# A change to a kernel

A Trainium2 kernel in Tile for eight cores. Each change is traced through the code before it is run; then its result is given, and at the end why.

## The reference

~~~python
import jax, jax.numpy as jnp
from jax import lax
import numpy as np
D_MODEL = 1024
BATCH = 1
SEQ = 1024
DEPTH = 1
CHUNK = 64
PLE_DIM = 256
EPS = 1e-6
LRU_WIDTH = D_MODEL // 2
LRU_BLOCKS = 8
LRU_BLOCK = LRU_WIDTH // LRU_BLOCKS
CONV_WIDTH = 4
LRU_C = 8.0
N_Q_HEADS = 8
N_KV_HEADS = 2
HEAD_DIM = 64
Q_GROUP = N_Q_HEADS // N_KV_HEADS
WINDOW = 128
WINDOW_CHUNKS = WINDOW // CHUNK
ATTN_WIDTH = N_Q_HEADS * HEAD_DIM
KV_WIDTH = N_KV_HEADS * HEAD_DIM
MIX_WIDTH = LRU_WIDTH + ATTN_WIDTH
IN_WIDTH = 2 * LRU_WIDTH + ATTN_WIDTH + 2 * KV_WIDTH
D_FF = 4 * D_MODEL
NEG_INF = -1e30
kernel_name = "hymba_rglru_swa_sink_alibi_block"
def rmsnorm(x, g):
    xf = x.astype(jnp.float32)
    y = xf * lax.rsqrt(jnp.mean(xf * xf, axis=-1, keepdims=True) + EPS)
    return (y * g.astype(jnp.float32)).astype(x.dtype)
def causal_depthwise_conv(x, w, b):
    s = x.shape[1]
    xp = jnp.pad(x, ((0, 0), (CONV_WIDTH - 1, 0), (0, 0)))
    out = b
    for k in range(CONV_WIDTH):
        out = out + xp[:, k:k + s] * w[k]
    return out
def _lin_rec_combine(e1, e2):
    a1, b1 = e1
    a2, b2 = e2
    return a1 * a2, a2 * b1 + b2
def rg_lru(x, w_a, b_a, w_i, b_i, lam):
    bsz, s, _ = x.shape
    xb = x.reshape(bsz, s, LRU_BLOCKS, LRU_BLOCK)
    r = jax.nn.sigmoid((jnp.einsum('bsnc,ncd->bsnd', xb, w_a).reshape(bsz, s, LRU_WIDTH) + b_a).astype(jnp.float32))
    ig = jax.nn.sigmoid((jnp.einsum('bsnc,ncd->bsnd', xb, w_i).reshape(bsz, s, LRU_WIDTH) + b_i).astype(jnp.float32))
    log_a = LRU_C * r * jax.nn.log_sigmoid(lam.astype(jnp.float32))
    a = jnp.exp(log_a)
    mult = jnp.sqrt(-jnp.expm1(2.0 * log_a))
    bterm = mult * (ig * x.astype(jnp.float32))
    _, h = lax.associative_scan(_lin_rec_combine, (a, bterm), axis=1)
    return h.astype(x.dtype)
def alibi_slopes(n_heads):
    return jnp.power(2.0, -8.0 * jnp.arange(1, n_heads + 1, dtype=jnp.float32) / n_heads)
def chunk_window_attention(q, k, v, sinks):
    bsz, s = q.shape[:2]
    nc = s // CHUNK
    pad = (WINDOW_CHUNKS - 1) * CHUNK
    kw = WINDOW_CHUNKS * CHUNK
    qc = q.reshape(bsz, nc, CHUNK, N_KV_HEADS, Q_GROUP, HEAD_DIM)
    kp = jnp.pad(k, ((0, 0), (pad, 0), (0, 0), (0, 0))).reshape(bsz, nc + WINDOW_CHUNKS - 1, CHUNK, N_KV_HEADS, HEAD_DIM)
    vp = jnp.pad(v, ((0, 0), (pad, 0), (0, 0), (0, 0))).reshape(bsz, nc + WINDOW_CHUNKS - 1, CHUNK, N_KV_HEADS, HEAD_DIM)
    kb = jnp.concatenate([kp[:, w:w + nc] for w in range(WINDOW_CHUNKS)], axis=2)
    vb = jnp.concatenate([vp[:, w:w + nc] for w in range(WINDOW_CHUNKS)], axis=2)
    scores = jnp.einsum('bcqhgd,bckhd->bhgcqk', qc, kb,
                        preferred_element_type=jnp.float32) * (HEAD_DIM ** -0.5)
    qi = jnp.arange(CHUNK)
    kj = jnp.arange(kw)
    dist = jnp.abs(pad + qi[:, None] - kj[None, :]).astype(jnp.float32)
    slopes = alibi_slopes(N_Q_HEADS).reshape(N_KV_HEADS, Q_GROUP)
    bias = -slopes[:, :, None, None, None] * dist[None, None, None]
    key_pos = jnp.arange(nc)[:, None] * CHUNK - pad + kj[None, :]
    valid = (key_pos >= 0)[None, None, None, :, None, :]
    scores = jnp.where(valid, scores + bias[None], NEG_INF)
    sink = jnp.broadcast_to(sinks.astype(jnp.float32).reshape(1, N_KV_HEADS, Q_GROUP, 1, 1, 1),
                            scores.shape[:-1] + (1,))
    probs = jax.nn.softmax(jnp.concatenate([scores, sink], axis=-1), axis=-1)[..., :kw]
    out = jnp.einsum('bhgcqk,bckhd->bcqhgd', probs.astype(v.dtype), vb)
    return out.reshape(bsz, s, ATTN_WIDTH)
def setup_float32(seed: int = 0) -> dict:
    key = jax.random.key(0)
    ks = jax.random.split(key, 24)
    f32 = jnp.float32
    def nrm(k, shape, scale):
        return jax.random.normal(k, shape, f32) * scale
    def gain(k, shape):
        return 1.0 + 0.05 * jax.random.normal(k, shape, f32)
    a0 = jax.random.uniform(ks[10], (DEPTH, LRU_WIDTH), f32, 0.9, 0.999)
    base = a0 ** (1.0 / LRU_C)
    lam = jnp.log(base) - jnp.log1p(-base)
    return {
        "x": nrm(ks[0], (BATCH, SEQ, D_MODEL), 1.0),
        "p": nrm(ks[1], (DEPTH, BATCH, SEQ, PLE_DIM), 1.0),
        "g_mix": gain(ks[2], (DEPTH, D_MODEL)),
        "w_in": nrm(ks[3], (DEPTH, D_MODEL, IN_WIDTH), D_MODEL ** -0.5),
        "w_conv": nrm(ks[4], (DEPTH, CONV_WIDTH, LRU_WIDTH), CONV_WIDTH ** -0.5),
        "b_conv": nrm(ks[5], (DEPTH, LRU_WIDTH), 0.02),
        "w_lru_a": nrm(ks[6], (DEPTH, LRU_BLOCKS, LRU_BLOCK, LRU_BLOCK), LRU_BLOCK ** -0.5),
        "b_lru_a": nrm(ks[7], (DEPTH, LRU_WIDTH), 0.02),
        "w_lru_i": nrm(ks[8], (DEPTH, LRU_BLOCKS, LRU_BLOCK, LRU_BLOCK), LRU_BLOCK ** -0.5),
        "b_lru_i": nrm(ks[9], (DEPTH, LRU_WIDTH), 0.02),
        "lru_lambda": lam,
        "sinks": nrm(ks[11], (DEPTH, N_Q_HEADS), 0.5),
        "g_lru_out": gain(ks[12], (DEPTH, LRU_WIDTH)),
        "g_attn_out": gain(ks[13], (DEPTH, ATTN_WIDTH)),
        "w_out": nrm(ks[14], (DEPTH, MIX_WIDTH, D_MODEL), MIX_WIDTH ** -0.5),
        "g_ffn": gain(ks[15], (DEPTH, D_MODEL)),
        "w_ff1": nrm(ks[16], (DEPTH, D_MODEL, D_FF), D_MODEL ** -0.5),
        "w_ff2": nrm(ks[17], (DEPTH, D_FF, D_MODEL), D_FF ** -0.5),
        "g_ple": gain(ks[18], (DEPTH, D_MODEL)),
        "w_ple_gate": nrm(ks[19], (DEPTH, D_MODEL, D_MODEL), D_MODEL ** -0.5),
        "w_ple_proj": nrm(ks[20], (DEPTH, PLE_DIM, D_MODEL), PLE_DIM ** -0.5),
        "g_final": gain(ks[21], (D_MODEL,)),
    }
def reference_float32(x, p, g_mix, w_in, w_conv, b_conv, w_lru_a, b_lru_a, w_lru_i, b_lru_i,
              lru_lambda, sinks, g_lru_out, g_attn_out, w_out, g_ffn, w_ff1, w_ff2,
              g_ple, w_ple_gate, w_ple_proj, g_final):
    bsz, s, _ = x.shape
    o1 = LRU_WIDTH
    o2 = 2 * LRU_WIDTH
    o3 = o2 + ATTN_WIDTH
    o4 = o3 + KV_WIDTH
    for i in range(DEPTH):
        h = rmsnorm(x, g_mix[i])
        z = h @ w_in[i]
        lx, lg = z[..., :o1], z[..., o1:o2]
        q = z[..., o2:o3].reshape(bsz, s, N_Q_HEADS, HEAD_DIM)
        k = z[..., o3:o4].reshape(bsz, s, N_KV_HEADS, HEAD_DIM)
        v = z[..., o4:].reshape(bsz, s, N_KV_HEADS, HEAD_DIM)
        lx = causal_depthwise_conv(lx, w_conv[i], b_conv[i])
        y_lru = rg_lru(lx, w_lru_a[i], b_lru_a[i], w_lru_i[i], b_lru_i[i], lru_lambda[i])
        y_lru = rmsnorm(y_lru * jax.nn.gelu(lg), g_lru_out[i])
        y_att = rmsnorm(chunk_window_attention(q, k, v, sinks[i]), g_attn_out[i])
        x = x + jnp.concatenate([y_lru, y_att], axis=-1) @ w_out[i]
        h = rmsnorm(x, g_ffn[i])
        x = x + jnp.square(jax.nn.relu(h @ w_ff1[i])) @ w_ff2[i]
        gate = jax.nn.sigmoid(rmsnorm(x, g_ple[i]) @ w_ple_gate[i])
        x = x + gate * (p[i] @ w_ple_proj[i])
    return rmsnorm(x, g_final)
_drawn_inputs = setup_float32
def setup_float32(seed=0):
    import zlib
    import numpy as np
    out = dict(_drawn_inputs(seed))
    spreads = {}
    factors = {'b_lru_a': 21.369, 'b_lru_i': 8.0, 'g_ple': 25.929}
    for name, (base, spread) in spreads.items():
        noise = np.random.default_rng([zlib.crc32(name.encode()), seed]).standard_normal(out[name].shape)
        drawn = base * np.exp(spread * noise) if base else spread * noise
        out[name] = __import__('jax').numpy.asarray(drawn.astype(out[name].dtype))
    for name, factor in factors.items():
        out[name] = (out[name] * factor).astype(out[name].dtype)
    return out
def setup_inputs():
    return {k: jnp.asarray(v).astype(jnp.bfloat16) for k, v in setup_float32(0).items()}
def reference(**inputs):
    out = reference_float32(**{k: v.astype(jnp.float32) for k, v in inputs.items()})
    return jax.tree.map(lambda v: v.astype(jnp.bfloat16), out)
~~~

## The kernel

This version passes the check below. Parts that the changes do not touch are left out, as marked.

~~~python
import numpy as np
import ml_dtypes
import concourse.bass as bass
from concourse import mybir
from concourse.libnrt import PhysicalAddress, get_dma_mask_from_physical, logical_to_physical_core_id
from concourse.masks import make_identity
F32 = mybir.dt.float32
BF = mybir.dt.bfloat16
ALU = mybir.AluOpType
ACT = mybir.ActivationFunctionType
AX = mybir.AxisListType
POOL = mybir.EngineType.Pool
GROUPS = [list(range(8))]
EPS = 1e-6
# ... lines 15 to 38 left out
def kernel(tc, ins, outs):
    nc = tc.nc
    out = outs[0]
    V, S, G, T = nc.vector, nc.scalar, nc.gpsimd, nc.tensor
# ... lines 43 to 46 left out
    with tc.sbuf_pool(name="sb", bufs=1) as sb, tc.psum_pool(name="ps", bufs=8) as ps, \
            tc.sbuf_pool(name="rlp", bufs=2) as rlp, tc.manual_schedule(engines=HAND):
        def st(name, shape, dt=F32, tag=None):
            return sb.tile(shape, dt, name=name, tag=tag or name)
        def bank(name, dt=F32):
            n = 512 if dt == F32 else 1024
            return ps.tile([128, n], dt, name=name, tag="bank")
        def bc(v, n, m):
            return v.unsqueeze(2).to_broadcast([128, n, m])
        def v2(ap):
            return ap.rearrange("p (c t) -> p c t", c=2)
        def v4(ap):
            return ap.rearrange("p (c t) -> p c t", c=4)
        cg = st("cg", [64, 128])
# ... lines 61 to 63 left out
        x_in = ins["x"][0]
# ... lines 65 to 68 left out
        C = {}
        def consts(tile, eng, names):
            row = 0
            for nm, n in names:
                if nm == "w_conv":
                    s_ = ins[nm][0].rearrange("t (c p) -> (t c) p", p=128)
                else:
                    s_ = ins[nm][0].rearrange("(k p) -> k p", p=128)
                eng.dma_start(out=tile[row:row + n, :], in_=s_)
                C[nm] = (tile, row, n)
                row += n
            return row
        cA = st("cA", [32, 128], BF)
        cB = st("cB", [16, 128], BF)
        cC = st("cC", [24, 128], BF)
        ones = st("ones", [128, 128], BF)
        V.memset(ones[:], 1.0)
        identf = st("identf", [128, 128])
        identb = st("identb", [128, 128], BF)
        identz = st("identz", [128, 512], BF)
        make_identity(nc, identf[:])
        G.tensor_copy(identb[:], identf[:])
        G.tensor_copy(identz[:, 0:128], identf[:])
        nB = consts(cB, G, (("lru_lambda", 4),))
        brow = st("brow", [1, 2, 512], BF)
        G.dma_start(out=brow[:, 0, :], in_=ins["b_lru_a"][0:1, :])
        G.dma_start(out=brow[:, 1, :], in_=ins["b_lru_i"][0:1, :])
        S.activation(ev[3][:].rearrange("p r f -> p (r f)").rearrange("p (a f) -> p a f", f=128), ones[:].unsqueeze(1).to_broadcast([128, 14, 128]), ACT.Copy, scale=0.0)
        nA = consts(cA, S, (("g_mix", 8), ("w_conv", 16), ("b_conv", 4)))
        wga = st("wga", [128, 4, 64], BF)
        wgi = st("wgi", [128, 4, 64], BF)
        S.dma_start(out=wga[:], in_=ins["w_lru_a"][0].rearrange("(c h) i o -> (h i) c o", h=2))
        S.dma_start(out=wgi[:], in_=ins["w_lru_i"][0].rearrange("(c h) i o -> (h i) c o", h=2))
        sink = st("sink", [128, 8], BF)
        biast = st("biast", [128, 1024], BF)
        rk = st("rk", [128, 16])
        w_in_d = ins["w_in"][0].rearrange("(k p) n -> p k n", p=128)
        w_lx = st("w_lx", [128, 8, 512], BF)
        w_q = st("w_q", [128, 8, 512], BF)
        w_kv = st("w_kv", [128, 8, 256], BF)
# ... lines 109 to 127 stand in the diff
        bda = st("bda", [128, 4, 128], BF)
        bdi = st("bdi", [128, 4, 128], BF)
        V.memset(bda[:], 0.0)
        V.memset(bdi[:], 0.0)
        onz = st("onz", [1, 512], BF)
        V.memset(onz[:, 128:512], 0.0)
        V.memset(onz[:, 0:128], 1.0)
        onesf = st("onesf", [128, 128])
        V.memset(onesf[:], 1.0)
        zer = st("zer", [128, 128])
        V.memset(zer[:], 0.0)
        for i in range(2):
            V.memset(ev[i][:], 0.0)
        G.memset(ev[2][:], 0.0)
        wrm = bank("wrm")
        def warm(n, rhs):
            for _ in range(n):
                T.matmul(wrm[:, 0:rhs.shape[-1]], identb[:], rhs, start=True, stop=True)
        warm(10, identz[:])
# ... lines 147 to 152 left out
        hT = st("hT", [128, 8, 192], BF)
        xn = st("xn", [128, 1024], BF)
        xnh = st("xnh", [64, 1024], BF)
        CC = {}
        def cv(nm):
            t_, a, n = C[nm]
            return CC[id(t_)][:, a:a + n]
        def rnorm(xt, np_, ss, r_):
            S.activation(junk[0:np_, 0:512], xt[:, 0:512], ACT.Square, accum_out=ss[:, 0:1])
            V.scalar_tensor_tensor(junk2[0:np_, :], xt[:, 512:1024], 1.0, xt[:, 512:1024], ALU.mult, ALU.mult, accum_out=ss[:, 1:2])
            V.tensor_scalar(r_[:], ss[:, 0:1], ss[:, 1:2], 1024 * EPS, ALU.add, ALU.add)
# ... lines 164 to 170 stand in the diff
        T.transpose(cps[:, 32:32 + nB], cB[0:nB, :], identb[0:nB, 0:nB])
        ccA = st("ccA", [128, 32])
        ccB = st("ccB", [128, 16])
        CC[id(cA)] = ccA
        CC[id(cB)] = ccB
        t0 = [bank("t0a", BF), bank("t0b", BF)]
        for k in range(8):
            T.transpose(t0[k // 4][:, 128 * (k % 4):128 * (k % 4) + 128], xn[:, 128 * k:128 * k + 128], identb[:])
        V.tensor_copy(ccA[:, 0:nA], cps[:, 0:nA])
        V.tensor_copy(ccB[:, 0:nB], cps[:, 32:32 + nB])
        V.tensor_scalar(xnh[:], xh[:], rh[:], 32.0, ALU.mult, ALU.mult)
# ... lines 182 to 193 stand in the diff
        la2 = st("la2", [128, 4])
        la3 = st("la3", [128, 4])
        c8h = st("c8h", [128, 4])
        dmy = st("dmy", [128, 1])
        epsb = st("epsb", [128, 1])
        diag = st("diag", [128, 16, 128], BF)
# ... lines 200 to 236 stand in the diff
                for c in range(2):
                    for k in range(8):
                        T.matmul(lxp[hh][:, 131 * c:131 * c + 131], w_lx[:, k, 128 * (2 * hh + c):128 * (2 * hh + c) + 128], hT[:, k, 61:192], start=(k == 0), stop=(k == 7))
# ... lines 240 to 274 stand in the diff
            aa = st("aa", [128, 4, 128])
            th = st("th", [128, 4, 128])
            q2 = st("q2", [128, 4, 128])
            w_a = st("w_a", [128, 4, 128])
            bt = st("bt", [128, 4, 128])
# ... lines 280 to 327 stand in the diff
                for j in range(4):
                    kk = kT if j // 2 == g else kTs
                    for c in range(2):
                        T.matmul(sk[g][64 * c:64 * c + 64, 128 * j:128 * j + 128], qT[64 * g:64 * g + 64, j, 64 * c:64 * c + 64],
                                 kk[64 * g:64 * g + 64, 64 * c:64 * c + 128], start=False, stop=True, skip_group_check=True)
            scores(0)
            for hh in range(2):
                V.tensor_tensor(bt[:, H[hh], :], bt[:, H[hh], :], w_a[:, H[hh], :], ALU.mult)
# ... lines 336 to 341 stand in the diff
            mx = st("mx", [128, 8])
            den = st("den", [128, 8])
            skf = st("skf", [128, 8])
            pr = st("pr", [128, 8, 128])
            prn = st("prn", [128, 8, 128], BF)
            sinkr = sink[:].rearrange("p (j r) -> p r j", r=2)
            GS = [slice(0, 4), slice(4, 8)]
            def rowmax(g):
                V.tensor_tensor(mx[:, GS[g]], mx[:, GS[g]], sinkr[:, g, :], ALU.max)
                V.tensor_tensor(skf[:, GS[g]], sinkr[:, g, :], mx[:, GS[g]], ALU.subtract)
                V.tensor_scalar(mx[:, GS[g]], mx[:, GS[g]], -1.0, None, ALU.mult)
            abT = st("abT", [8, 128])
            V.tensor_reduce(mx[:, GS[0]], v4(sk[0][:]), AX.X, ALU.max)
            V.tensor_copy(abT[:], abp[0:8, 0:128])
# ... lines 356 to 412 stand in the diff
            ob = bank("ob")
            ob3 = v4(ob[:])
            def ptrans(g):
                for h in range(4 * g, 4 * g + 4):
                    T.transpose(ptb[g][:, 128 * (h % 4):128 * (h % 4) + 128], prn[:, h, :], identb[:])
                S.activation(pT[:, GS[g], :], v4(ptb[g][:, 0:512]), ACT.Copy)
            def pv(g):
                for c in range(2):
                    for kv in range(2):
                        T.matmul(ob3[64 * g:64 * g + 64, 2 * kv:2 * kv + 2, 64 * c:64 * c + 64], vv[:, c, 64 * kv:64 * kv + 64],
                                 pT[:, 4 * g + 2 * kv:4 * g + 2 * kv + 2, 64 * c:64 * c + 64], start=True, stop=True, skip_group_check=True)
# ... lines 424 to 427 left out
            def ms_sum(name, sq):
                b = bank(name + "b")
                for j in range(4):
                    T.matmul(b[:, 0:1], sq[:, j, :], ones[:, 0:1], start=(j == 0), stop=(j == 3))
                c_ = st(name + "c", [128, 1])
                V.tensor_scalar(c_[:], b[:, 0:1], 1.0 / 512, EPS, ALU.mult, ALU.add)
                G.tensor_tensor(c_[:], c_[:], mhalf[:], ALU.pow)
                nrm[name] = c_
            def ms_bc(name):
                dg = st(name + "d", [128, 128], tag="dg")
                V.tensor_scalar(dg[:], identf[:], nrm[name][:], None, ALU.mult)
# ... lines 439 to 444 stand in the diff
            ptrans(1)
            x1p[:] = [bank("x1p%d" % i) for i in range(4)]
            for i in range(4):
                T.matmul(x1p[i][:, 0:256], xo[:, 256 * i:256 * i + 128], identz[:, 0:256], start=True, stop=False, skip_group_check=True)
            for m in range(1, 8, 2):
# ... lines 450 to 458 stand in the diff
            yan = st("yan", [128, 4, 128], BF, tag="sql")
            S.activation(sqa[:], ob3, ACT.Square)
            V.tensor_tensor(yag[:], ob3, bc(cv("g_attn_out"), 4, 128), ALU.mult)
            for k in range(2):
                for m in range(8):
                    T.matmul(x1c(m), wo_l[:, k, 128 * m:128 * m + 128], yln[:, k, :], start=False, stop=False, skip_group_check=True)
            ms_sum("s_a", sqa)
            for k in range(2, 4):
                for m in range(8):
                    T.matmul(x1c(m), wo_l[:, k, 128 * m:128 * m + 128], yln[:, k, :], start=False, stop=False, skip_group_check=True)
            s_a = ms_bc("s_a")
            for hh in range(2):
                V.tensor_tensor(yan[:, H[hh], :], yag[:, H[hh], :], s_a.unsqueeze(1).to_broadcast([128, 2, 128]), ALU.mult)
            for k in range(4):
                for m in range(8):
                    T.matmul(x1c(m), wo_a[:, k, 128 * m:128 * m + 128], yan[:, k, :], start=False, stop=(k == 3), skip_group_check=True)
            w2 = [st("w2_%d" % i, [128, 4, 1024], BF, tag=(None, None, "wo_l", "wo_a")[i]) for i in range(4)]
            w2_d = ins["w_ff2"][0].rearrange("(m p) n -> p m n", p=128)
            w_g = [st("w_g%d" % i, [128, 4, 1024], BF, tag=("w_lx", "w_lg")[i]) for i in range(2)]
            wg_d = ins["w_ple_gate"][0].rearrange("(k p) n -> p k n", p=128)
# ... lines 479 to 481 left out
            gf = cv("g_ffn")
            for i in range(4):
                if i % 2 == 0:
                    V.tensor_tensor(h2[:, 2 * i:2 * i + 2, :], v2(x1p[i][:, 0:256]), bc(gf[:, 2 * i:2 * i + 2], 2, 128), ALU.mult)
                else:
                    for m in range(2 * i, 2 * i + 2):
                        S.activation(h2[:, m, :], x1c(m), ACT.Copy, scale=gf[:, m:m + 1])
            def pair_send(dst, src, sem):
                for arm in tc.SwitchCoreId([POOL], n=128):
                    pa_ = PhysicalAddress.from_phys(arm.pa.phys ^ 1)
                    m = get_dma_mask_from_physical(arm.pa.phys, arm.pa.phys ^ 1)
# ... lines 493 to 507 stand in the diff
                late(w_g[i][0:1, 0, 0:1], w_g[i][:], wg_d[:, 4 * i:4 * i + 4, :])
            late(gfin[0:1, 0:1], gfin[:], gfin_d.to_broadcast([128, 1024]))
            for i in (1, 3, 0, 2):
                S.activation(sq1[:, 2 * i:2 * i + 2, :], v2(x1p[i][:, 0:256]), ACT.Square)
            for i in (0, 2, 1, 3):
                V.tensor_copy(x1T[:, 2 * i:2 * i + 2, :], v2(x1p[i][:, 0:256]))
            af = st("af", [128, 2, 16, 128], BF, tag="w_q")
            r2 = st("r2", [128, 128])
            def bc4(ap):
                return ap.unsqueeze(1).to_broadcast([128, 4, 128])
            def ff1(src, who):
                for m4 in range(4):
                    b = bank("f1")
                    for mm in range(4):
                        for k in range(8):
                            T.matmul(b[:, 128 * mm:128 * mm + 128], w1[m4][:, k, 128 * mm:128 * mm + 128], src[:, k, :], start=(k == 0), stop=(k == 7))
                    if who == 0 and m4 == 0:
                        rb = bank("rb")
                        for m in range(8):
                            T.matmul(rb[:, 0:128], ones[:], sq1[:, m, :], start=(m == 0), stop=(m == 7))
                        V.tensor_scalar(r2[:], rb[:, 0:128], 1.0 / 1024, EPS, ALU.mult, ALU.add)
                        V.reciprocal(r2[:], r2[:])
                    rl = rlp.tile([128, 4, 128], BF, name="rl")
                    S.activation(rl[:], v4(b[:]), ACT.Relu)
                    dst = af[:, who, 4 * m4:4 * m4 + 4, :]
                    if who:
                        V.tensor_tensor(dst, rl[:], rl[:], ALU.mult)
                    else:
                        rq = rlp.tile([128, 4, 128], F32, name="rq")
# ... lines 537 to 554 stand in the diff
            px = st("px", [128, 8, 128], BF, tag="q2")
            for hf in range(2):
                b = bank("fp")
                for mm in range(4):
                    ff2c(b[:, 128 * mm:128 * mm + 128], 4 * hf + mm, 1)
                S.activation(px[:, 4 * hf:4 * hf + 4, :], v4(b[:]), ACT.Copy)
            pair_send(pxr[:], px[:], s_px)
            S.activation(dmy[:], r2[:, 0:1], ACT.Tanh)
            base = st("base", [128, 8, 128], tag="pr")
            for hf in range(2):
                sl = slice(4 * hf, 4 * hf + 4)
                V.tensor_tensor(base[:, sl, :], pxr[:, sl, :], bc4(r2[:]), ALU.mult)
                V.tensor_tensor(base[:, sl, :], base[:, sl, :], x1T[:, sl, :], ALU.add)
            x2b = st("x2b", [128, 8, 128], BF, tag="la")
            h3 = st("h3", [128, 8, 128], BF, tag="bt")
            sq3 = st("sq3", [128, 8, 128], BF, tag="aa")
            gp = cv("g_ple")
            gt = st("gt", [128, 1024], tag="diag")
            x3 = st("x3", [128, 1024], tag="x1T")
            u2 = st("u2", [128, 1024], tag="w_pp")
            r3 = st("r3", [128, 1])
            t3 = [bank("t3a", BF), bank("t3b", BF)]
            b3 = bank("s3b")
            def post(m):
                T.matmul(b3[:, 0:1], sq3[:, m, :], ones[:, 0:1], start=(m == 0), stop=(m == 7))
                T.transpose(t3[m // 4][:, 128 * (m % 4):128 * (m % 4) + 128], x2b[:, m, :], identb[:])
            for m in range(8):
                b = bank("fo_")
                ff2c(b[:, 0:128], m, 0)
                V.tensor_tensor(x2b[:, m, :], b[:, 0:128], base[:, m, :], ALU.add)
                V.tensor_scalar(h3[:, m, :], x2b[:, m, :], gp[:, m:m + 1], None, ALU.mult)
                S.activation(sq3[:, m, :], x2b[:, m, :], ACT.Square)
                for j in ((), (), (), (), (0,), (1, 2), (3,), (4, 5))[m]:
                    post(j)
                if m == 6:
                    V.tensor_tensor(u2[:, 0:512], t3[0][:, 0:512], pp[:, 0:512], ALU.add)
            CS = [slice(0, 320), slice(320, 640), slice(640, 896), slice(896, 1024)]
            gbk = []
            for qq in range(4):
                b = bank("gb")
                n = CS[qq].stop - CS[qq].start
                for k in range(8):
                    if qq == 0 and k == 7:
                        post(6)
                        post(7)
                        V.tensor_scalar(r3[:], b3[:, 0:1], 1024 * EPS, 1.0 / 256, ALU.add, ALU.mult)
                        G.tensor_tensor(r3[:], r3[:], mhalf[:], ALU.pow)
                        V.tensor_tensor(u2[:, 512:1024], t3[1][:, 0:512], pp[:, 512:1024], ALU.add)
                    T.matmul(b[:, 0:n], h3[:, k, :], w_g[k // 4][:, k % 4, CS[qq]], start=(k == 0), stop=(k == 7))
                gbk.append(b[:, 0:n])
            fo = st("fo", [128, 1024], BF, tag="xn")
            x3g = st("x3g", [128, 512], tag="hl")
            s4 = st("s4", [128, 4])
            def tanh_(qq):
                S.activation(gt[:, CS[qq]], gbk[qq], ACT.Tanh, scale=r3[:])
            def mix(qq):
                sl = CS[qq]
                V.tensor_tensor(gt[:, sl], gt[:, sl], pp[:, sl], ALU.mult)
                V.tensor_tensor(x3[:, sl], gt[:, sl], u2[:, sl], ALU.add)
                if qq < 2:
                    s2 = slice(sl.start, min(sl.stop, 512))
                    G.tensor_tensor(x3g[:, s2], x3[:, s2], gfin[:, s2], ALU.mult)
            def ssq(qq):
                S.activation(junk[:, CS[qq]], x3[:, CS[qq]], ACT.Square, accum_out=s4[:, qq:qq + 1])
# ... lines 619 to 631 left out
            V.tensor_reduce(r4[:], s4[:], AX.X, ALU.add)
            V.tensor_scalar(r4[:], r4[:], 1024 * EPS, 1.0 / 1024, ALU.add, ALU.mult)
            G.tensor_tensor(r4[:], r4[:], mhalf[:], ALU.pow)
            S.activation(fo[:, 0:256], x3g[:, 0:256], ACT.Copy, scale=r4[:])
            V.scalar_tensor_tensor(fo[:, 512:768], x3[:, 512:768], r4[:], gfin[:, 512:768], ALU.mult, ALU.mult)
            S.activation(fo[:, 256:512], x3g[:, 256:512], ACT.Copy, scale=r4[:])
# ... lines 638 to 655 left out
~~~

## The check

Each version is built for the chip and then run in the instruction-level simulator with its race detector on. The run must end, and the outputs must be finite and agree with the reference within bounds. A version can fail by a data race, a semaphore race, a deadlock, NaN or inf, wrong values, a read of memory that it has not written, or a refusal by the build. The simulator fills memory that was never written with NaN and refuses most reads of bytes that still belong to an earlier tile. Tile gives a tile its slot at its first write; tiles of one tag take their slots in the order in which the code first writes them, while other ready work may be reordered; a deadlock over slots is found when the kernel is built.

## Change 1, to the kernel above

~~~diff
--- before.py
+++ after.py
@@ -109,19 +109,21 @@
         w_lg = st("w_lg", [128, 8, 512], BF)
         nc.sync.dma_start(out=w_lx[:], in_=w_in_d[:, :, 0:512])
         nc.sync.dma_start(out=rk[:], in_=rank_d[bass.ds(pid, 1), :, :].rearrange("o p f -> (o p) f"))
+        nc.sync.dma_start(out=w_kv[:], in_=w_in_d[:, :, 1536:1792])
+        nc.sync.dma_start(out=w_lg[:], in_=w_in_d[:, :, 512:1024])
+        nc.sync.dma_start(out=w_q[:], in_=w_in_d[:, :, 1024:1536])
         nc.sync.dma_start(out=biast[:], in_=bias_d[bass.ds(pid, 1), :, :].rearrange("o p f -> (o p) f"))
         nc.sync.dma_start(out=sink[:], in_=ins["sinks"][0:1, :].to_broadcast([128, 8]))
-        nc.sync.dma_start(out=w_q[:], in_=w_in_d[:, :, 1024:1536])
-        nc.sync.dma_start(out=w_kv[:], in_=w_in_d[:, :, 1536:1792])
-        nc.sync.dma_start(out=w_lg[:], in_=w_in_d[:, :, 512:1024])
+        nC = consts(cC, nc.sync, (("g_lru_out", 4), ("g_attn_out", 4), ("g_ffn", 8), ("g_ple", 8)))
+        p_in = st("p_in", [128, 256], BF)
+        w_pp = st("w_pp", [128, 2, 1024], BF)
+        nc.sync.dma_start(out=p_in[:], in_=ins["p"][0, 0])
+        nc.sync.dma_start(out=w_pp[:], in_=ins["w_ple_proj"][0].rearrange("(k p) n -> p k n", p=128))
         wo_a = st("wo_a", [128, 4, 1024], BF)
         wo_l = st("wo_l", [128, 4, 1024], BF)
         wo_d = ins["w_out"][0].rearrange("(k p) n -> p k n", p=128)
-        nc.sync.dma_start(out=wo_l[:], in_=wo_d[:, 0:4, :])
-        nc.sync.dma_start(out=wo_a[:], in_=wo_d[:, 4:8, :])
         w1 = [st("w1_%d" % i, [128, 8, 512], BF) for i in range(4)]
         w1_d = ins["w_ff1"][0].rearrange("(k p) n -> p k n", p=128)
-        nc.sync.dma_start(out=w1[0][:], in_=w1_d[:, :, 0:512])
         mhalf = st("mhalf", [128, 1])
         V.memset(mhalf[:], -0.5)
         V.memset(identz[:, 128:512], 0.0)
@@ -164,7 +166,6 @@
             G.tensor_tensor(r_[:], r_[:], mhalf[0:np_, :], ALU.pow)
         rnorm(xo, 128, ss0, r0)
         rnorm(xh, 64, ssh, rh)
-        nC = consts(cC, G, (("g_lru_out", 4), ("g_attn_out", 4), ("g_ffn", 8), ("g_ple", 8)))
         V.tensor_scalar(xn[:], xo[:], r0[:], 32.0, ALU.mult, ALU.mult)
         cps = bank("cps", BF)
         T.transpose(cps[:, 0:nA], cA[0:nA, :], identb[0:nA, 0:nA])
@@ -182,12 +183,19 @@
         t1 = bank("t1", BF)
         for k in range(8):
             T.transpose(t1[:, 64 * k:64 * k + 64], xnh[:, 128 * k:128 * k + 128], identb[0:64, 0:64])
-        warm(4, xn[:, 0:256])
+        gab = [bank("gab%d" % i) for i in range(2)]
+        H = [slice(0, 2), slice(2, 4)]
+        def gate(hh, w, c):
+            return gab[hh][:, 256 * w + 128 * c:256 * w + 128 * c + 128]
+        for hh in range(2):
+            for w in range(2):
+                for c in range(2):
+                    c4 = 2 * hh + c
+                    if w == 0 and c == 0:
+                        T.matmul(gab[hh][:], brow[0:1, w, 128 * c4:128 * c4 + 128], onz[:], start=True, stop=False, skip_group_check=True)
+                    else:
+                        T.matmul(gate(hh, w, c), brow[0:1, w, 128 * c4:128 * c4 + 128], ones[0:1, :], start=False, stop=False, skip_group_check=True)
         gm = cv("g_mix")
-        V.tensor_tensor(hT[:, 0:4, 64:192], v4(t0[0][:, 0:512]), bc(gm[:, 0:4], 4, 128), ALU.mult)
-        for k in range(4, 8):
-            S.activation(hT[:, k, 64:192], t0[1][:, 128 * (k - 4):128 * (k - 4) + 128], ACT.Copy, scale=gm[:, k:k + 1])
-        V.tensor_tensor(hT[:, :, 0:64], t1[:, 0:512].rearrange("p (k t) -> p k t", k=8), bc(gm, 8, 64), ALU.mult)
         lam = cv("lru_lambda")
         la0 = st("la0", [128, 4])
         la1 = st("la1", [128, 4])
@@ -200,37 +208,22 @@
         def mkdiag(c, eng):
             for t in range(4):
                 eng.tensor_scalar(diag[:, 4 * t + c, :], identb[:], cv("w_conv")[:, 4 * t + c:4 * t + c + 1], None, ALU.mult)
+        mkdiag(2, G)
+        mkdiag(3, G)
+        V.tensor_tensor(hT[:, 0:4, 64:192], v4(t0[0][:, 0:512]), bc(gm[:, 0:4], 4, 128), ALU.mult)
+        for k in range(4, 8):
+            S.activation(hT[:, k, 64:192], t0[1][:, 128 * (k - 4):128 * (k - 4) + 128], ACT.Copy, scale=gm[:, k:k + 1])
         V.tensor_scalar(la0[:], lam, -1.0, None, ALU.mult)
         V.tensor_tensor(la0[:], la0[:], lam, ALU.min)
+        V.tensor_tensor(hT[:, :, 0:64], t1[:, 0:512].rearrange("p (k t) -> p k t", k=8), bc(gm, 8, 64), ALU.mult)
         S.activation(la1[:], la0[:], ACT.Exp)
-        mkdiag(3, G)
+        S.activation(la3[:], la1[:], ACT.Ln, bias=onesf[:, 0:1])
+        S.activation(dmy[:], onesf[:, 0:1], ACT.Tanh)
         mkdiag(0, V)
-        V.tensor_scalar(la2[:], la1[:], 1.0, None, ALU.add)
-        S.activation(la3[:], la2[:], ACT.Ln)
-        V.tensor_scalar(la2[:], la2[:], -1.0, 1e-30, ALU.add, ALU.add)
-        V.reciprocal(la2[:], la2[:])
-        for bd, wg in ((bda, wga), (bdi, wgi)):
-            for h in range(2):
-                V.tensor_copy(bd[64 * h:64 * h + 64, :, 64 * h:64 * h + 64], wg[64 * h:64 * h + 64])
         mkdiag(1, V)
-        wks = st("wks", [128, 8, 2, 64], BF)
-        for g in range(2):
-            G.tensor_copy(wks[:, :, g, :], w_kv[:, :, 64 - 64 * g:128 - 64 * g])
         with tc.collective(replica_groups=GROUPS, shared_outs=[cg[:], hxr[:], pxr[:]] + [e[:] for e in ev], sems=7) as cc:
             s_cg, s_hx, s_px, s_o0, s_o1, s_o2, s_o3 = cc.sems
             s_out = [s_o0, s_o1, s_o2, s_o3]
-            H = [slice(0, 2), slice(2, 4)]
-            gab = [bank("gab%d" % i) for i in range(2)]
-            def gate(hh, w, c):
-                return gab[hh][:, 256 * w + 128 * c:256 * w + 128 * c + 128]
-            for hh in range(2):
-                for w in range(2):
-                    for c in range(2):
-                        c4 = 2 * hh + c
-                        if w == 0 and c == 0:
-                            T.matmul(gab[hh][:], brow[0:1, w, 128 * c4:128 * c4 + 128], onz[:], start=True, stop=False, skip_group_check=True)
-                        else:
-                            T.matmul(gate(hh, w, c), brow[0:1, w, 128 * c4:128 * c4 + 128], ones[0:1, :], start=False, stop=False, skip_group_check=True)
             lxb = st("lxb", [128, 4, 131], BF)
             lxp = [bank("lxp0"), bank("lxp1")]
             for hh in range(2):
@@ -240,35 +233,49 @@
             def lx_out(hh):
                 V.tensor_copy(lxb[:, H[hh], :], v2(lxp[hh][:, 0:262]))
                 V.tensor_scalar(lxb[:, H[hh], 0:3], lxb[:, H[hh], 0:3], rk[:, 0:1], None, ALU.mult)
+            kvb = bank("kvb")
+            def vproj(c):
+                for k in range(8):
+                    T.matmul(kvb[:, 192 + 128 * c:320 + 128 * c], hT[:, k, 64 * c:64 * c + 128], w_kv[:, k, 128:256], start=(k == 0), stop=(k == 7))
+            lx_out(0)
+            V.tensor_scalar(la2[:], la1[:], 1.0, None, ALU.add)
+            for bd, wg in ((bda, wga), (bdi, wgi)):
+                for h in range(2):
+                    V.tensor_copy(bd[64 * h:64 * h + 64, :, 64 * h:64 * h + 64], wg[64 * h:64 * h + 64])
+            lx_out(1)
+            V.tensor_scalar(la2[:], la2[:], -1.0, 1e-30, ALU.add, ALU.add)
             V.tensor_scalar(la3[:], la3[:], 1e-30, None, ALU.add)
-            V.tensor_tensor(la3[:], la3[:], la2[:], ALU.mult)
+            V.reciprocal(la2[:], la2[:])
+            vproj(0)
+            cvb = [bank("cvb0"), bank("cvb1")]
+            lxc = st("lxc", [128, 4, 128], BF)
+            for hh in range(2):
+                for c in range(2):
+                    for t in range(4):
+                        T.matmul(cvb[hh][:, 128 * c:128 * c + 128], diag[:, 4 * t + 2 * hh + c, :], lxb[:, 2 * hh + c, t:t + 128], start=(t == 0), stop=(t == 3))
+                V.tensor_tensor(lxc[:, H[hh], :], v2(cvb[hh][:, 0:256]), bc(cv("b_conv")[:, H[hh]], 2, 128), ALU.add)
+                if hh == 0:
+                    V.tensor_tensor(la3[:], la3[:], la2[:], ALU.mult)
             V.tensor_tensor(la3[:], la3[:], la1[:], ALU.mult)
             V.tensor_scalar(la0[:], lam, 0.0, None, ALU.min)
             V.tensor_tensor(la0[:], la0[:], la3[:], ALU.subtract)
             V.tensor_scalar(c8h[:], la0[:], 4.0, None, ALU.mult)
-            lx_out(0)
-            mkdiag(2, V)
-            V.memset(epsb[:], EPS)
-            S.activation(dmy[:], epsb[:], ACT.Tanh)
-            lx_out(1)
-            cvb = [bank("cvb0"), bank("cvb1")]
-            lxc = st("lxc", [128, 4, 128], BF)
-            for hh in range(2):
-                for c in range(2):
-                    for t in range(4):
-                        T.matmul(cvb[hh][:, 128 * c:128 * c + 128], diag[:, 4 * t + 2 * hh + c, :], lxb[:, 2 * hh + c, t:t + 128], start=(t == 0), stop=(t == 3))
-                V.tensor_tensor(lxc[:, H[hh], :], v2(cvb[hh][:, 0:256]), bc(cv("b_conv")[:, H[hh]], 2, 128), ALU.add)
             qT = st("qT", [128, 4, 128], BF)
-            qb = bank("qb")
-            def qproj(j):
-                for k in range(8):
-                    T.matmul(qb[:, 128 * j:128 * j + 128], w_q[:, k, 128 * j:128 + 128 * j], hT[:, k, 64:192], start=(k == 0), stop=(k == 7))
             for hh in range(2):
                 for w, bd in enumerate((bda, bdi)):
                     for c in range(2):
                         T.matmul(gate(hh, w, c), bd[:, 2 * hh + c, :], lxc[:, 2 * hh + c, :], start=False, stop=True, skip_group_check=True)
+            lgb = bank("lgb")
+            for c in range(4):
+                for k in range(8):
+                    T.matmul(lgb[:, 128 * c:128 * c + 128], w_lg[:, k, 128 * c:128 * c + 128], hT[:, k, 64:192], start=(k == 0), stop=(k == 7))
+            vproj(1)
+            for k in range(8):
+                T.matmul(kvb[:, 0:192], w_kv[:, k, 0:128], hT[:, k, :], start=(k == 0), stop=(k == 7))
+            qb = bank("qb")
             for j in range(4):
-                qproj(j)
+                for k in range(8):
+                    T.matmul(qb[:, 128 * j:128 * j + 128], w_q[:, k, 128 * j:128 + 128 * j], hT[:, k, 64:192], start=(k == 0), stop=(k == 7))
             ta = st("ta", [128, 4, 128])
             ti = st("ti", [128, 4, 128])
             la = st("la", [128, 4, 128])
@@ -280,48 +287,37 @@
             hl = st("hl", [128, 4, 128])
             ac = st("ac", [128, 4, 128])
             ab = st("ab", [128, 2, 4])
-            smt = st("smt", [128, 4])
-            for hh in range(2):
-                S.activation(ta[:, H[hh], :], v2(gab[hh][:, 0:256]), ACT.Tanh, scale=0.5)
-                V.scalar_tensor_tensor(la[:, H[hh], :], ta[:, H[hh], :], 1.0, bc(c8h[:, H[hh]], 2, 128), ALU.add, ALU.mult)
-            V.tensor_reduce(smt[:], la[:], AX.X, ALU.add)
-            S.activation(ti[:, H[0], :], v2(gab[0][:, 256:512]), ACT.Tanh, scale=0.5)
-            for hh in range(2):
-                S.activation(aa[:, H[hh], :], la[:, H[hh], :], ACT.Exp)
-                V.tensor_tensor(q2[:, H[hh], :], aa[:, H[hh], :], aa[:, H[hh], :], ALU.mult)
-                S.activation(th[:, H[hh], :], la[:, H[hh], :], ACT.Tanh, scale=-1.0)
-                V.scalar_tensor_tensor(w_a[:, H[hh], :], q2[:, H[hh], :], 1.0, th[:, H[hh], :], ALU.add, ALU.mult)
-            S.activation(ti[:, H[1], :], v2(gab[1][:, 256:512]), ACT.Tanh, scale=0.5)
-            S.activation(ab[:, 0, :], smt[:], ACT.Exp)
-            for hh in range(2):
-                G.tensor_tensor(bt[:, H[hh], :], ti[:, H[hh], :], lxc[:, H[hh], :], ALU.mult)
-                G.tensor_tensor(bt[:, H[hh], :], bt[:, H[hh], :], lxc[:, H[hh], :], ALU.add)
-            kvb = bank("kvb")
-            for k in range(8):
-                T.matmul(kvb[:, 0:192], w_kv[:, k, 0:128], hT[:, k, :], start=(k == 0), stop=(k == 7))
-            for c in range(2):
-                for k in range(8):
-                    T.matmul(kvb[:, 192 + 128 * c:320 + 128 * c], hT[:, k, 64 * c:64 * c + 128], w_kv[:, k, 128:256], start=(k == 0), stop=(k == 7))
-            ksb = bank("ksb")
-            for k in range(8):
-                T.matmul(ksb[:, 0:192], wks[:, k, :, :].rearrange("p g d -> p (g d)"), hT[:, k, :], start=(k == 0), stop=(k == 7))
             kT = st("kT", [128, 192], BF)
             kTs = st("kTs", [128, 192], BF)
             vv = st("vv", [128, 2, 128], BF)
-            S.activation(w_a[:, H[0], :], w_a[:, H[0], :], ACT.Sqrt, scale=0.25)
-            S.activation(w_a[:, H[1], :], w_a[:, H[1], :], ACT.Sqrt, scale=0.25)
-            S.activation(qT[:], v4(qb[:]), ACT.Copy, scale=0.125)
-            V.tensor_copy(kT[:], kvb[:, 0:192])
-            V.tensor_copy(kTs[:], ksb[:, 0:192])
-            S.activation(vv[:], v2(kvb[:, 192:448]), ACT.Copy)
-            lgb = bank("lgb")
-            for c in range(4):
-                for k in range(8):
-                    T.matmul(lgb[:, 128 * c:128 * c + 128], w_lg[:, k, 128 * c:128 * c + 128], hT[:, k, 64:192], start=(k == 0), stop=(k == 7))
             lgh = st("lgh", [128, 512], tag="ta")
             u = st("u", [128, 512], tag="th")
-            S.activation(u[:], lgb[:], ACT.Square)
+            for hh in range(2):
+                S.activation(ta[:, H[hh], :], v2(gab[hh][:, 0:256]), ACT.Tanh, scale=0.5)
+                V.scalar_tensor_tensor(la[:, H[hh], :], ta[:, H[hh], :], 1.0, bc(c8h[:, H[hh]], 2, 128), ALU.add, ALU.mult)
+                S.activation(ti[:, H[hh], :], v2(gab[hh][:, 256:512]), ACT.Tanh, scale=0.5)
+                G.tensor_tensor(bt[:, H[hh], :], ti[:, H[hh], :], lxc[:, H[hh], :], ALU.mult)
+                G.tensor_tensor(bt[:, H[hh], :], bt[:, H[hh], :], lxc[:, H[hh], :], ALU.add)
+            for hh in range(2):
+                S.activation(aa[:, H[hh], :], la[:, H[hh], :], ACT.Exp)
+                S.activation(th[:, H[hh], :], la[:, H[hh], :], ACT.Tanh, scale=-1.0)
+                V.tensor_tensor(q2[:, H[hh], :], aa[:, H[hh], :], aa[:, H[hh], :], ALU.mult)
+                V.scalar_tensor_tensor(w_a[:, H[hh], :], q2[:, H[hh], :], 1.0, th[:, H[hh], :], ALU.add, ALU.mult)
+            for c in range(4):
+                V.tensor_tensor_scan(ac[:, c, :], aa[:, c, :], zer[:], 1.0, ALU.mult, ALU.add)
+            V.tensor_scalar(ab[:, 0, :], ac[:, :, 127], rk[:, 0:1], None, ALU.mult)
+            for hh in range(2):
+                S.activation(w_a[:, H[hh], :], w_a[:, H[hh], :], ACT.Sqrt, scale=0.25)
+            S.activation(u[:], lgb[:], ACT.Square, scale=0.21145921592589)
             S.activation(lgh[:], lgb[:], ACT.Copy, scale=0.5)
+            S.activation(dmy[:], onesf[:, 0:1], ACT.Tanh)
+            V.tensor_copy(kT[:], kvb[:, 0:192])
+            ksb = bank("ksb")
+            for g in range(2):
+                T.matmul(ksb[64 * g:64 * g + 64, 0:192], identb[:, 64 - 64 * g:128 - 64 * g], kT[:], start=True, stop=True, skip_group_check=True)
+            S.activation(vv[:], v2(kvb[:, 192:448]), ACT.Copy)
+            S.activation(kTs[:], ksb[:, 0:192], ACT.Copy)
+            S.activation(qT[:], v4(qb[:]), ACT.Copy)
             sk = [bank("sc0"), bank("sc1")]
             def scores(g):
                 T.matmul(sk[g][:], identb[:], biast[:, 512 * g:512 * g + 512], start=True, stop=False, skip_group_check=True)
@@ -336,6 +332,8 @@
                 for c in range(2 * hh, 2 * hh + 2):
                     V.tensor_tensor_scan(hl[:, c, :], aa[:, c, :], bt[:, c, :], 0.0, ALU.mult, ALU.add)
             V.tensor_copy(ab[:, 1, :], hl[:, :, 127])
+            V.scalar_tensor_tensor(u[:], u[:], 1.0, lgh[:], ALU.add, ALU.mult)
+            S.activation(u[:], u[:], ACT.Tanh, scale=1.5957691216057308)
             abp = bank("abp")
             T.transpose(abp[0:8, 0:128], ab[:].rearrange("p a c -> p (a c)"), identf[:])
             scores(1)
@@ -356,57 +354,52 @@
             rowmax(0)
             inc = cc.remote_dma_broadcast_einops(cg[:], abT[:], remote_sem=s_cg, repeat="R p f -> S (R p) f")
             cc.wait_inc(s_cg, inc, acquire=[cg[:]])
-            for i in range(1, 4):
-                G.tensor_copy(w1[i][0:1, 0, 0:1], abT[0:1, 0:1])
-                nc.sync.dma_start(out=w1[i][:], in_=w1_d[:, :, 512 * i:512 * i + 512])
+            for t_, d_ in [(wo_l, wo_d[:, 0:4, :]), (wo_a, wo_d[:, 4:8, :])] + [(w1[i], w1_d[:, :, 512 * i:512 * i + 512]) for i in range(4)]:
+                G.tensor_copy(t_[0:1, 0, 0:1], abT[0:1, 0:1])
+                nc.sync.dma_start(out=t_[:], in_=d_)
+            cgp = bank("cgp")
+            T.matmul(cgp[:, 0:64], cg[:], identf[0:64, 0:64].rearrange("p (r x) -> p x r", r=8), start=True, stop=True)
             cps3 = bank("cps3", BF)
             T.transpose(cps3[:, 0:nC], cC[0:nC, :], identb[0:nC, 0:nC])
+            ptp = bank("ptp", BF)
+            for k in range(2):
+                T.transpose(ptp[:, 128 * k:128 * k + 128], p_in[:, 128 * k:128 * k + 128], identb[:])
             ccC = st("ccC", [128, 24])
             CC[id(cC)] = ccC
-            V.tensor_scalar(u[:], u[:], 0.044715, 1.0, ALU.mult, ALU.add)
-            V.tensor_tensor(u[:], u[:], lgh[:], ALU.mult)
-            S.activation(u[:], u[:], ACT.Tanh, scale=1.5957691216057308)
             V.tensor_reduce(mx[:, GS[1]], v4(sk[1][:]), AX.X, ALU.max)
             rowmax(1)
-            V.tensor_copy(ccC[:, 0:nC], cps3[:, 0:nC])
             def exps(g):
                 for h in range(4 * g, 4 * g + 4):
                     S.activation(pr[:, h, :], sk[g][:, 128 * (h % 4):128 * (h % 4) + 128], ACT.Exp, bias=mx[:, h:h + 1], accum_out=den[:, h:h + 1])
                 S.activation(skf[:, GS[g]], skf[:, GS[g]], ACT.Exp)
-            exps(0)
-            exps(1)
-            for c in range(4):
-                V.tensor_tensor_scan(ac[:, c, :], aa[:, c, :], zer[:], 1.0, ALU.mult, ALU.add)
-            V.scalar_tensor_tensor(u[:], u[:], 1.0, lgh[:], ALU.add, ALU.mult)
-            u3 = v4(u[:])
-            g1 = st("g1", [128, 4, 128], tag="w_a")
-            g2 = st("g2", [128, 4, 128], tag="ti")
-            G.tensor_tensor(g2[:], ac[:], u3, ALU.mult)
-            V.tensor_tensor(g1[:], hl[:], u3, ALU.mult)
             def probs(g):
                 V.tensor_tensor(den[:, GS[g]], den[:, GS[g]], skf[:, GS[g]], ALU.add)
                 V.reciprocal(den[:, GS[g]], den[:, GS[g]])
                 V.tensor_tensor(prn[:, GS[g], :], pr[:, GS[g], :], bc(den[:, GS[g]], 4, 128), ALU.mult)
-            cgp = bank("cgp")
-            T.transpose(cgp[:, 0:64], cg[:], identf[0:64, 0:64])
-            cv4 = cgp[:, 0:64].rearrange("p (r a c) -> p a c r", r=8, a=2)
-            ca = st("ca", [128, 4, 8])
+            exps(0)
+            exps(1)
+            ch = st("ch", [128, 32])
             cb = st("cb", [128, 4, 8])
-            probs(0)
-            V.tensor_copy(ca[:], cv4[:, 0])
-            V.tensor_copy(cb[:], cv4[:, 1])
-            V.memset(ca[:, :, 0:1], 0.0)
-            ch = st("ch", [128, 32])
-            V.tensor_tensor_scan(ch[:], ca[:].rearrange("p c r -> p (c r)"), cb[:].rearrange("p c r -> p (c r)"), 0.0, ALU.mult, ALU.add)
+            ca = st("ca", [128, 32])
+            V.tensor_copy(ca[:], cgp[:, 0:32])
+            V.tensor_tensor_scan(ch[:], ca[:], cgp[:, 32:64], 0.0, ALU.mult, ALU.add)
+            V.scalar_tensor_tensor(u[:], u[:], 1.0, lgh[:], ALU.add, ALU.mult)
             V.tensor_tensor(cb[:], ch[:].rearrange("p (c r) -> p c r", c=4), rk[:, 1:9].unsqueeze(1).to_broadcast([128, 4, 8]), ALU.mult)
             hin = st("hin", [128, 4])
             V.tensor_reduce(hin[:], cb[:], AX.X, ALU.add)
+            V.tensor_copy(ccC[:, 0:nC], cps3[:, 0:nC])
+            hc = st("hc", [128, 4, 128], tag="w_a")
+            for c in range(4):
+                V.scalar_tensor_tensor(hc[:, c, :], ac[:, c, :], hin[:, c:c + 1], hl[:, c, :], ALU.mult, ALU.add)
+            probs(0)
             yl = st("yl", [128, 4, 128], BF)
             sql = st("sql", [128, 4, 128], BF)
-            for c in range(4):
-                V.scalar_tensor_tensor(yl[:, c, :], g2[:, c, :], hin[:, c:c + 1], g1[:, c, :], ALU.mult, ALU.add)
-            for hh in range(2):
-                S.activation(sql[:, H[hh], :], yl[:, H[hh], :], ACT.Square)
+            V.tensor_tensor(yl[:], hc[:], v4(u[:]), ALU.mult)
+            S.activation(sql[:], yl[:], ACT.Square)
+            ylg = st("ylg", [128, 4, 128], BF)
+            G.tensor_tensor(ylg[:], yl[:], bc(cv("g_lru_out"), 4, 128), ALU.mult)
+            pT2 = st("pT2", [128, 2, 128], BF)
+            S.activation(pT2[:], v2(ptp[:, 0:256]), ACT.Copy)
             probs(1)
             ptb = [bank("ptb0", BF), bank("ptb1", BF)]
             pT = st("pT", [128, 8, 128], BF)
@@ -439,6 +432,12 @@
                 b2 = bank(name + "e")
                 T.matmul(b2[:, 0:128], onesf[:], dg[:], start=True, stop=True)
                 return b2[:, 0:128]
+            pp = st("pp", [128, 1024])
+            for hf in range(2):
+                b = bank("ppb")
+                for k in range(2):
+                    T.matmul(b[:], pT2[:, k, :], w_pp[:, k, 512 * hf:512 * hf + 512], start=(k == 0), stop=(k == 1))
+                S.activation(pp[:, 512 * hf:512 * hf + 512], b[:], ACT.Copy, scale=0.5)
             ptrans(0)
             pv(0)
             ms_sum("s_l", sql)
@@ -450,9 +449,8 @@
                 T.matmul(x1c(m), xo[:, 128 * m:128 * m + 128], identb[:], start=False, stop=False, skip_group_check=True)
             s_l = ms_bc("s_l")
             yln = st("yln", [128, 4, 128], BF)
-            gl = cv("g_lru_out")
-            for c in range(4):
-                V.scalar_tensor_tensor(yln[:, c, :], yl[:, c, :], gl[:, c:c + 1], s_l, ALU.mult, ALU.mult)
+            for hh in range(2):
+                V.tensor_tensor(yln[:, H[hh], :], ylg[:, H[hh], :], s_l.unsqueeze(1).to_broadcast([128, 2, 128]), ALU.mult)
             pv(1)
             sqa = st("sqa", [128, 4, 128], BF)
             yag = st("yag", [128, 4, 128], BF)
@@ -493,15 +491,11 @@
                     cc.remote_dma(dst, src, remote_sem=sem, pid=pa_.pnc, routing_id=pa_.rid, dma_engine_mask=m)
                 cc.wait_inc(sem, 16, acquire=[dst])
             pair_send(hxr[:], h2[:], s_hx)
-            p_in = st("p_in", [128, 256], BF)
-            w_pp = st("w_pp", [128, 2, 1024], BF)
             gfin = st("gfin", [128, 1024], BF)
             gfin_d = ins["g_final"].rearrange("(o n) -> o n", o=1)
             def late(t, dst, src):
                 G.tensor_copy(t, h2[0:1, 7, 0:1])
                 nc.sync.dma_start(out=dst, in_=src)
-            late(w_pp[0:1, 0, 0:1], w_pp[:], ins["w_ple_proj"][0].rearrange("(k p) n -> p k n", p=128))
-            late(p_in[0:1, 0:1], p_in[:], ins["p"][0, 0])
             for i in range(4):
                 late(w2[i][0:1, 0, 0:1], w2[i][:], w2_d[:, 4 * i:4 * i + 4, :])
             for i in range(2):
@@ -537,18 +531,7 @@
                         V.tensor_tensor(rq[:], rl[:], rl[:], ALU.mult)
                         V.tensor_tensor(dst, rq[:], bc4(r2[:]), ALU.mult)
             ff1(h2, 0)
-            ptp = bank("ptp", BF)
-            for k in range(2):
-                T.transpose(ptp[:, 128 * k:128 * k + 128], p_in[:, 128 * k:128 * k + 128], identb[:])
-            pT2 = st("pT2", [128, 2, 128], BF)
-            V.tensor_copy(pT2[:], v2(ptp[:, 0:256]))
             ff1(hxr, 1)
-            pp = st("pp", [128, 1024])
-            for hf in range(2):
-                b = bank("ppb")
-                for k in range(2):
-                    T.matmul(b[:], pT2[:, k, :], w_pp[:, k, 512 * hf:512 * hf + 512], start=(k == 0), stop=(k == 1))
-                S.activation(pp[:, 512 * hf:512 * hf + 512], b[:], ACT.Copy, scale=0.5)
             def ff2c(dst, m, who):
                 for k in range(16):
                     T.matmul(dst, w2[k // 4][:, k % 4, 128 * m:128 * m + 128], af[:, who, k, :], start=(k == 0), stop=(k == 15))
~~~

### Trace

1. The hunks in order.
 - Sync loads are reordered. `cC`, `p_in` and `w_pp` load early; `wo_l`, `wo_a` and `w1[0]` leave this place.
 - `consts(cC, G, ...)` goes.
 - `warm(4, ...)` goes, and the gate-bias matmuls into `gab` with `H` move up.
 - `mkdiag(2, G)` and `mkdiag(3, G)` come first, the hT writes move, `Ln` takes a bias, and `wks` goes.
 - `vproj` writes kvb columns 192:448; the la2/la3 chain is spread out; lgb and the kv projections move before qb.
 - The gate block is rewritten: `smt` goes, the `ac` scan comes early, `ab[:, 0, :]` comes from `ac`, `kTs` comes from a permutation of `kT`, and `qT` has a new copy.
 - The gelu pieces move.
 - The late loads are triggered by `abT`; `cgp` becomes a matmul; `ca` changes shape; `hc` replaces `g1`/`g2`; `ylg` is new and `pT2` moves up.
 - `pp` is built before `ptrans(0)`; `yln` comes from `ylg`; the old `p_in`/`w_pp`/`pp` code goes.

2. Loads: does every early read have its writer? `cC` rows 0:24 are written by `consts(cC, nc.sync, ...)`, before the transpose into `cps3`. `p_in` and `w_pp` are written before `ptp` and `ppb`. For the six late tensors, `G.tensor_copy(t_[0:1, 0, 0:1], abT[0:1, 0:1])` writes one element, then the DMA overwrites it. That overlap makes the DMA follow the copy, and later matmuls read the DMA's bytes. The tags "wo_l" and "wo_a" pass to w2[2] and w2[3] only after the out-projection, so this holds.

3. gab: can the early bias be lost? The first matmul, `gab[hh][:], ..., onz[:], start=True`, covers all 512 columns: the bias in 0:128 and zeros in 128:512. The next three use start=False and add in 128:256, 256:384 and 384:512. The gate matmuls later add with start=False. No other tile owns that bank meanwhile, so no other start clears its bits. `brow`, `onz` and `ones` have earlier writers.

4. kvb: does a second start=True harm an earlier region? vproj(0) writes 192:320 and closes at k=7. vproj(1) writes 320:448, then 0:192 is written. The Trainium skill's PSUM page states that a first-flag matmul clears the bits over the whole bank but not the data. No group is open across another one's start, so the finished sums stay.

5. Bank slots: eight. Order of first writes: wrm, cps, t0a, t0b, t1, gab0, gab1, lxp0, then lxp1 in a ninth place. lxp1 can take the slot of a finished bank such as wrm. kvb can follow cps once ccA and ccB are copied; cvb0 and cvb1 can follow t0a and t0b once hT is written. lgb and qb can follow t1 and lxp0 after `lx_out`. Then ksb needs one more: the cvb banks are read out into lxc by then. sc0, sc1, abp, cgp, cps3 and ptp follow as gab, lgb, qb, kvb and ksb are read by S and V. Those readers do not depend on the new bank, so no cycle shows. Later, ptb1, ob, four x1p, s_l's sum bank and its broadcast bank make eight, all reachable.

6. The log-sigmoid chain: `la3 = Ln(la1 + 1)` through `bias=onesf[:, 0:1]`, and `la2 = la1 + 1` on V. Then la2 has 1 subtracted with 1e-30 added, is inverted, and multiplies la3 and la1. That is the former algebra. `epsb` loses its memset; the printed lines have no other read of it, and the left-out lines are not guessed at.

7. Carry: ab[:, 0, c] = ac[:, c, 127] * rk[:, 0:1]. ac is the running product of aa from 1.0, so its last column equals exp of the summed la. rk[:, 0:1] is the factor already used on the halo of lxb, so rank 0's decay becomes zero where `V.memset(ca[:, :, 0:1], 0.0)` did that. cgp: the rhs column at x*8 + r is identity row r*8 + x, so cgp[:, x*8 + r] = cg[r*8 + x]. For x = 0..3 columns 0:32 hold the decays as (c r), and 32:64 the states. The scan takes one PSUM input, `cgp[:, 32:64]`, and `ca` from SBUF, within the one-PSUM-input rule of the Trainium skill's PSUM page. hc = ac * hin + hl, then times u: equal to the former g2 * hin + g1.

8. Gelu: 0.21145921592589 squared is 0.044715, so u = 0.044715 x². Then (u + 1) * 0.5x, tanh with 1.59577, and (u + 1) * lgh. The `u` in tag "th" is first written after w_a has read th, and `lgh` in "ta" after la has read ta. The values agree.

9. kTs: for g=0 the lhsT `identb[:, 64:128]` sends kT rows 64:128 to partitions 0:64; for g=1 columns 0:64 send rows 0:64 to partitions 64:128. That is the swap `wks` made. The bf16 input is rounded already, so nothing changes.

10. qT: the removed line is `S.activation(qT[:], v4(qb[:]), ACT.Copy, scale=0.125)`; the added one is `S.activation(qT[:], v4(qb[:]), ACT.Copy)`. Is HEAD_DIM ** -0.5 = 0.125 applied elsewhere now? w_q is loaded straight from w_in by DMA. hT is x normalised times g_mix and serves lx, lg, k and v as well. kT is a plain `V.tensor_copy` of kvb, and kTs is a permuted copy with plain identb. In `scores`, biast goes in through identb with weight one and q·k is added. `exps` calls `ACT.Exp, bias=mx[:, h:h + 1]` with no scale, and `rowmax` compares sk directly with the sinks. So no line restores the factor.

11. Size: each score is q·k + bias rather than q·k/8 + bias. q and k entries have spread near 1, so the 64-term product has spread near 8 where it should be near 1. For chunk 0, a middle head and the last head alike, the softmax becomes close to one-hot. The maximum is subtracted, so everything stays finite. `g_attn_out` normalisation fixes only the size of a row, not its mixture of values, so the attention half of x1 changes by an amount comparable with itself and reaches every output row.

12. Rest: yln = yl * g * s_l with ylg, the same product. u2's tag "w_pp" is written after the pp matmuls have read w_pp. pp keeps its 0.5.

13. Forecast: the ordering, slots and bank use all close on printed lines. The missing 0.125 acts on every schedule and every core, and yields finite, clearly wrong attention outputs. A comparison failure is expected.

Verdict before the run: it gives wrong values (chance of passing: 5 in 100).

### Result

The version gave wrong values.

~~~text
AssertionError: relative error 5.409026e-01 > 2e-2
assert 0.5409025888227473 < 0.02
~~~

## Trying a fix

Step 10 already found this: `qT` is copied from `qb` without `scale=0.125`, and no printed line restores the factor. The comparison's relative error 5.409026e-01 against 2e-2 fits finite but wrong attention. Scaling at this copy serves the products with both `kT` and `kTs`, leaving bias and sinks unscaled.

~~~diff
--- before.py
+++ after.py
@@ -318,5 +318,5 @@
             S.activation(vv[:], v2(kvb[:, 192:448]), ACT.Copy)
             S.activation(kTs[:], ksb[:, 0:192], ACT.Copy)
-            S.activation(qT[:], v4(qb[:]), ACT.Copy)
+            S.activation(qT[:], v4(qb[:]), ACT.Copy, scale=0.125)
             sk = [bank("sc0"), bank("sc1")]
             def scores(g):
~~~

Each score becomes q·k/8 plus bias again, as the reference has it, and a power of two costs no precision in bf16. No tile, bank, semaphore or ordering changes. The carry, gelu, `kTs`, `hc` and `pp` rewrites agree with the former algebra on the printed lines. The remaining risk is a second numerical fault hidden beneath the large error, or one resting on left-out lines. Chance of passing: 94 in 100.

The patched version passed the check.

The pass confirms that the missing factor was the whole fault under this check: the one restored `scale=0.125` brings every output within bounds. The patched version was not run on a chip. The patch cures the fault, since the scores themselves change, and adds no order. It gives up only the unscaled copy into `qT`; the rest of the change stays. No other printed place needs the same mend.

## Why change 1 failed

The rule comes from the reference: `scores` are multiplied by `HEAD_DIM ** -0.5` before the ALiBi bias and the sinks join them, so the factor must act once, on q·k alone. Before the change the scaled copy into `qT` did that for both `kT` and `kTs`, and nothing else in the printed code did. A chip runs the same instructions and would be wrong too (not run).

The trace in hindsight. Step 10 decided it, by following the value from the removed scale to the softmax, and step 11 gave the size. The pass of the patched version speaks in the simulator for steps 2 to 9 and 12, whose lines it keeps. Step 7 rested on `rk` being zero for rank 0, whose table is left out, and step 5 on no other bank use in left-out lines.

To carry over. When a change rewrites or moves a PSUM evacuation such as the copy into `qT`, compare its `scale=` with the removed line, and if it is gone or changed, follow the value to the places that use it, here as far as the softmax, for a line that makes up the difference.
